# A change to a kernel

A Trainium2 kernel in raw Bass. Each change is traced through the code before it is run; then its result is given, and at the end why.

## The inputs

From the reference program:

~~~python
D_MODEL = 1024
BATCH = 1
SEQ = 256
DEPTH = 1
DEC_BATCH = 1
DEC_SEQ = 512
PAST_LEN = 128
EPS = 1e-6
NEG_INF = -1e30
N_Q_HEADS = 16
N_KV_HEADS = 4
Q_PER_KV = N_Q_HEADS // N_KV_HEADS
HEAD_DIM = 64
ATTN_WIDTH = N_Q_HEADS * HEAD_DIM
KV_WIDTH = N_KV_HEADS * HEAD_DIM
WINDOW = 128
ATTN_BLOCK = 128
ROPE_THETA = 10000.0
D_INNER = 2 * D_MODEL
SSM_HEAD_DIM = 64
N_SSM_HEADS = D_INNER // SSM_HEAD_DIM
N_SSM_GROUPS = 4
HEADS_PER_GROUP = N_SSM_HEADS // N_SSM_GROUPS
D_STATE = 128
BC_WIDTH = N_SSM_GROUPS * D_STATE
CONV_DIM = D_INNER + 2 * BC_WIDTH
CONV_W = 7
CHUNK = 128
N_EXPERT_GROUPS = 4
EXPERTS_PER_GROUP = 8
N_EXPERTS = N_EXPERT_GROUPS * EXPERTS_PER_GROUP
TOP_K = 2
D_EXPERT = 512
ROW_BLOCK = 128
PROJ_SIZES = (ATTN_WIDTH, KV_WIDTH, KV_WIDTH, D_INNER, CONV_DIM, N_SSM_HEADS, N_SSM_HEADS, D_MODEL, D_MODEL)
D_PROJ = sum(PROJ_SIZES)
kernel_name = 'hybrid_swa_ssd_hmoe_encoder'
~~~

The reference program's inputs, by name, type and shape:

~~~text
x_prompt: float32 [1, 256, 1024]
x_sample: float32 [1, 512, 1024]
norm_mix: float32 [1, 1024]
w_in: float32 [1, 1024, 8768]
q_norm: float32 [1, 64]
k_norm: float32 [1, 64]
attn_sink: float32 [1, 16]
conv_w: float32 [1, 7, 3072]
conv_b: float32 [1, 3072]
a_log_fwd: float32 [1, 32]
a_log_bwd: float32 [1, 32]
dt_bias_fwd: float32 [1, 32]
dt_bias_bwd: float32 [1, 32]
d_skip: float32 [1, 32]
ssm_norm: float32 [1, 2048]
w_out_attn: float32 [1, 1024, 1024]
w_out_ssm: float32 [1, 2048, 1024]
w_o: float32 [1, 1024, 1024]
norm_ffn: float32 [1, 1024]
w_router_group: float32 [1, 1024, 4]
b_router_group: float32 [1, 4]
w_router_expert: float32 [1, 1024, 32]
b_router_expert: float32 [1, 32]
w_gate: float32 [1, 32, 1024, 512]
w_up: float32 [1, 32, 1024, 512]
w_down: float32 [1, 32, 512, 1024]
~~~

## The kernel

This version passes the check below. Parts that the changes do not touch are left out, as marked.

~~~python
from contextlib import ExitStack
import concourse.bass as bass
import numpy as np
from concourse import mybir
F32 = mybir.dt.float32
I32 = mybir.dt.int32
F32R = mybir.dt.float32r
ALU = mybir.AluOpType
ACT = mybir.ActivationFunctionType
AX = mybir.AxisListType
P = 128
SEQS = (256, 512)
TOK = sum(SEQS)
NT = TOK // P
FIRST = (0, SEQS[0] // P)
TILES = tuple(n // P for n in SEQS)
D = 1024
KD = D // P
EPS = 1e-6
HQ, HKV, HD = 16, 4, 64
QPK = HQ // HKV
HALF = HD // 2
NQK = HQ + HKV
DI = 2 * D
SG, SH, SP_ = 4, 32, 64
HPG = SH // SG
GW = HPG * SP_
NS = 128
CW = 7
PAD = CW // 2
XBC0 = HQ * HD + 2 * HKV * HD + DI
Z0 = HQ * HD + 2 * HKV * HD
DT0 = XBC0 + DI + 2 * SG * NS
GA0 = DT0 + 2 * SH
GS0 = GA0 + D
GC = (GW + 2 * NS) // P
GCOLS = GW + 2 * NS
RAW = sum(n + 2 * PAD for n in SEQS)
CONV = RAW - 2 * PAD
POS = [t * P + (2 * PAD if t >= FIRST[1] else 0) for t in range(NT)]
NG, NE_G, NEXP = 4, 8, 32
DE = 512
KE = DE // P
CAP = 96
NBLK = -(-TOK // CAP)
NOV = (2 * TOK - 1) // CAP
ZW = D // 4
EARLY = 2
NO_ROW = 4096.0
BIG = 1e30
TINY = 1e-37
RING = 3
FIRST_TILES = (HQ * HD + 2 * HKV * HD + DI) // P
# ... lines 54 to 60 stand in the diff
OUT_PIECE = ATT_PIECE + ATT_SIDES
SSM_PIECE = OUT_PIECE + D // P
ALL_PIECES = SSM_PIECE + DI // P
WIDE = 3 * P
CHUNKS, CHUNK_COLS = 6, 2 * D
C_ID, C_UP, C_LO, C_SU, C_ONE = 0, P, 2 * P, 3 * P, 4 * P
C_R4 = 5 * P
C_R8 = C_R4 + NG
C_EC = C_R8 + NE_G
C_BLK = C_EC + NEXP
NBI = 16
C_NH = C_BLK + NBI
C_SLOT = C_NH + 1
C_TOK = C_SLOT + CAP
C_LATE = C_TOK + 2 * NT
C_MASK = C_LATE
C_COS = C_MASK + WIDE
NPOS = max(SEQS)
C_SIN = C_COS + NPOS
C_MEAN = C_SIN + NPOS
C_SWAP = C_MEAN + NQK * NQK * HD // P
C_SPREAD = C_SWAP + P
C_N = C_SPREAD + NQK * HD
P_GMIX, P_GSSM, P_CONV = 0, KD, KD + DI // P
P_GQK = P_CONV + SG * GC * (CW + 1)
P_N = P_GQK + NQK * HD // P
R_DTB, R_ALOG, R_SKIP, R_SINK = 0, 64, 128, 160
R_BR = 176
R_FFN = R_BR + NG + NEXP
R_N = R_FFN + D
def pack_constants():
    c = np.zeros((P, C_N), np.float32)
    i = np.arange(P)
    c[:, C_ID:C_ID + P] = np.eye(P)
    c[:, C_UP:C_UP + P] = i[:, None] <= i[None, :]
    c[:, C_LO:C_LO + P] = i[:, None] >= i[None, :]
    c[:, C_SU:C_SU + P] = i[:, None] < i[None, :]
    c[:, C_ONE:C_ONE + P] = 1.0
    c[:, C_MASK:C_MASK + P] = np.where(i[None, :] >= i[:, None], 0.0, -BIG)
    c[:, C_MASK + 2 * P:C_MASK + WIDE] = np.where(i[None, :] <= i[:, None], 0.0, -BIG)
    inv = (1.0 / (np.float32(10000.0) ** (np.arange(0, HD, 2, dtype=np.float32) / np.float32(HD)))).astype(np.float32)
    ang = inv[i % HALF, None] * np.arange(NPOS, dtype=np.float32)[None, :]
    c[:, C_COS:C_COS + NPOS] = np.cos(ang)
    c[:, C_SIN:C_SIN + NPOS] = np.where(i[:, None] % HD < HALF, -np.sin(ang), np.sin(ang))
    for n in range(NQK * HD // P):
        c[i, C_MEAN + n * NQK + 2 * n + i // HD] = 1.0 / HD
    c[:, C_SPREAD:C_N] = i[:, None] == np.arange(NQK * HD)[None, :] // HD
    c[:, C_SWAP:C_SWAP + P] = i[:, None] == (i[None, :] ^ HALF)
    c[:, C_R4:C_R4 + NG] = NG - np.arange(NG)
    c[:, C_R8:C_R8 + NE_G] = NE_G - np.arange(NE_G)
    c[:, C_EC:C_EC + NEXP] = CAP * np.arange(NEXP)
    c[:, C_BLK:C_BLK + NBI] = np.arange(NBI)
    c[:, C_NH] = -0.5
    c[:, C_SLOT:C_SLOT + CAP] = np.arange(CAP)
    c[:, C_TOK:C_TOK + 2 * NT] = 1 + i[:, None] + P * np.arange(2 * NT)[None, :]
    return c
class Core:
    pass
def open_stage(core):
    nc, own = core.nc, ExitStack()
    def sb(name, shape, dt=F32):
        return own.enter_context(nc.sbuf_tensor(name, shape, dt))
    def sem(name):
        return own.enter_context(nc.semaphore(name))
    return own, sb, sem
def passing_semaphores(core):
    core.passing = []
    def sem(name):
        core.passing.append(core.nc.alloc_semaphore(name))
        return core.passing[-1]
    return sem
def clear_passed(core, pool):
    for passed in core.passed:
        pool.sem_clear(passed)
def release_passed(core):
    for passed in core.passed:
        core.nc.release_semaphore(passed)
class Pair:
    def __init__(self, sb, name, shape):
        self.high, self.low = sb(f"{name}_high", shape, F32R), sb(f"{name}_low", shape, F32R)
# ... lines 141 to 167 left out
def front(core):
# ... lines 169 to 175 left out
    with own:
        x_all = sb("x_all", [P, NT, D])
        square = sb("norm_square", [P, D])
        mean = sb("norm_mean", [P, NT])
        rstd = sb("norm_rstd", [P, NT])
        h = [sb(f"norm_h{u}", [P, D]) for u in range(2)]
# ... lines 182 to 189 left out
        side = [sb(f"front_side{n}", [P, TOK]) for n in range(FRONT)]
# ... lines 191 to 205 left out
        with nc.Block() as block:
            @block.sync
            def _(sp):
# ... lines 209 to 216 left out
                for n in range(FRONT):
# ... lines 218 to 220 left out
                    if n == FRONT - 2:
# ... lines 222 to 225 left out
                sp.wait_ge(side_out, 16 * FRONT)
            @block.tensor
            def _(pe):
# ... lines 229 to 273 left out
                pe.wait_ge(first_left, FRONT)
# ... lines 275 to 290 left out
            def _(act):
# ... lines 292 to 294 left out
                def squares(t):
                    act.wait_ge(x_in[max(n for n, (t0, _) in enumerate(LOADS) if t0 <= t)], 16)
                    act.activation(square[:, :], x_all[:, t, :], ACT.Square, scale=D ** -0.5,
# ... lines 298 to 314 left out
                for t in range(NT):
# ... lines 316 to 324 left out
                    if 0 < t <= FRONT:
# ... lines 326 to 329 left out
                for n in range(FRONT):
# ... lines 331 to 346 left out
            def _(pool):
                pool.memset(core.zeros[:, :], 0.0)
                pool.sem_inc(core.pieces.split, RING)
                pool.wait_ge(const_in, 16)
                def roots(t):
                    pool.wait_ge(mean_ok, t + 1)
                    rsqrt(core, pool, rstd[:, t:t + 1], mean[:, t:t + 1]).then_inc(rstd_ok, 1)
                for t in range(AHEAD):
                    roots(t)
                for t in range(NT):
                    if t + AHEAD < NT:
                        roots(t + AHEAD)
                    pool.wait_ge(high_ok, 2 * t + 1)
                    at = (slice(None), slice(0, 4), slice(t * P, (t + 1) * P))
                    pool.tensor_tensor(core.h.low[at], hT[0][:, :, :], core.h.high[at].bitcast(F32),
                                       ALU.subtract).then_inc(first_low_ok, 1)
                    if t >= FRONT:
                        lower_piece(pool, core, t - FRONT)
                for n in range(FRONT):
                    lower_piece(pool, core, n + RING)
            @block.vector
            def _(dve):
                def scaled(t):
                    dve.wait_ge(rstd_ok, t + 1)
                    if t >= 2:
                        dve.wait_ge(tr_done, 2 * (t - 1))
                    dve.tensor_scalar(h[t % 2][:, :], x_all[:, t, :], rstd[:, t:t + 1], None,
                                      ALU.mult).then_inc(h_ok, 1)
                dve.wait_ge(core.params_in, 32)
                for t in range(2):
                    scaled(t)
                for t in range(NT):
                    for j in range(2):
                        n = 2 * t + j
                        dve.wait_ge(tr_done, n + 1)
                        if t:
                            dve.wait_ge((first_low_ok, second_low_ok)[j], t)
                        gain = core.feat[:, P_GMIX + 4 * j:P_GMIX + 4 * j + 4]
                        dve.tensor_tensor(hT[j][:, :, :], core.bank[n % 4][:, :].rearrange("p (k t) -> p k t", k=4),
                                          gain.unsqueeze(2).to_broadcast([P, 4, P]), ALU.mult).then_inc(gained, 1)
                    if t + 2 < NT:
                        scaled(t + 2)
                    dve.wait_ge(high_ok, 2 * t + 2)
                    at = (slice(None), slice(4, 8), slice(t * P, (t + 1) * P))
                    dve.tensor_tensor(core.h.low[at], hT[1][:, :, :], core.h.high[at].bitcast(F32),
                                      ALU.subtract).then_inc(second_low_ok, 1)
                    if t == 0:
                        dve.wait_ge(w_high_ok, 1)
                        dve.tensor_tensor(w_pair.low[:, :, :], core.w_dt[:, :, :], w_pair.high[:, :, :].bitcast(F32),
                                          ALU.subtract).then_inc(w_low_ok, 1)
                dve.wait_ge(dt_mm, 1)
                bias = core.row[:, R_DTB:R_DTB + H2].unsqueeze(1).to_broadcast([P, NT, H2])
                dve.tensor_tensor(raw[:, :, :], core.bank[0][:, 0:NT * H2].rearrange("p (t h) -> p t h", t=NT),
                                  bias, ALU.add)
                dve.drain()
                dve.scalar_tensor_tensor(low[:, :, :], raw[:, :, :], -1.0, raw[:, :, :], ALU.mult, ALU.min)\
                    .then_inc(raw_ok, 1)
                dve.wait_ge(soft_ok, 1)
                dve.scalar_tensor_tensor(dt[:, :, :], raw[:, :, :], 0.0, low[:, :, :], ALU.max, ALU.add)
                dve.drain()
                dve.wait_ge(rate_ok, 1)
                dve.scalar_tensor_tensor(a[:, :, :], dt[:, :, :], -1.0,
                                         rate[:, :].unsqueeze(1).to_broadcast([P, NT, H2]),
                                         ALU.mult, ALU.mult).then_inc(a_ok, 1)
                dve.tensor_scalar(tab["log_dt"], dt[:, :, :], TINY, None, ALU.max).then_inc(dt_ok, 1)
                dve.wait_ge(sums_done, 1)
                for d in range(2):
                    psum = core.bank[4][:, d * NT * SH:(d + 1) * NT * SH].rearrange("p (t h) -> p t h", t=NT)
                    dve.tensor_copy(tab["cum"][:, :, d * SH:(d + 1) * SH], psum)
                total = core.bank[7][:, 0:NT * H2].rearrange("p (t h) -> p t h", t=NT)
                dve.tensor_copy(tab["decay"], total)
                dve.drain()
                dve.tensor_copy(tab["reach"], tab["cum"])
                dve.tensor_tensor(tab["to_end"], tab["decay"], tab["cum"], ALU.subtract).then_inc(exp_in_ok, 1)
                for d in range(2):
                    dve.wait_ge(sums_done, 2 + d)
                    dve.tensor_copy(sumT[:, d, 0:4 * P], core.bank[6 - d][0:SH, :])
                    dve.tensor_copy(sumT[:, d, 4 * P:TOK], core.bank[d][0:SH, 0:2 * P])\
                        .then_inc(sumT_ok, 1)
                dve.wait_ge(exp_ok, 1)
                dve.tensor_tensor(tab["to_end"], tab["to_end"], dt[:, :, :], ALU.mult)
TURN = GC + SIDES
# ... lines 429 to 435 stand in the diff
    return XBC0 + DI + (SG * NS if ct > GW // P else 0) + g * NS
def side_column(n):
    return n * P if n < FIRST_TILES else GA0 + (n - FIRST_TILES) * P
def piece_column(n):
    if n < FRONT:
        return side_column(n)
    if n < FRONT + GC:
        return xbc_column(0, n - FRONT)
    g = min((n - FRONT - GC) // TURN, SG - 1)
    at = n - FRONT - GC - TURN * g
    if g < SG - 1:
        return xbc_column(g + 1, XBC_AT.index(at)) if at in XBC_AT else \
            side_column(FRONT + SIDES * g + SIDE_AT.index(at))
    return side_column(FRONT + SIDES * g + at)
class Pieces:
    def __init__(self, core, sb):
        self.raw = [sb(f"w_raw{u}", [P, KD, P]) for u in range(RING)]
        self.pair = [Pair(sb, f"w_w{u}", [P, KD, P]) for u in range(RING)]
        self.loaded, self.rounded, self.split, self.done = core.piece_sems
    def load(self, sp, n, u, columns):
        sp.wait_ge(self.split, n + 1)
        sp.dma_start(self.raw[u][:, :, :], columns).then_inc(self.loaded[u], 16)
    def round(self, act, n, u, turn):
        act.wait_ge(self.loaded[u], 16 * turn + 16)
        act.wait_ge(self.done, 2 * n + 2)
        act.activation(self.pair[u].high[:, :, :], self.raw[u][:, :, :], ACT.Copy).then_inc(self.rounded, 1)
    def lower(self, pool, n, u):
        pool.wait_ge(self.rounded, n + 1)
        pool.tensor_tensor(self.pair[u].low[:, :, :], self.raw[u][:, :, :], self.pair[u].high[:, :, :].bitcast(F32),
                           ALU.subtract).then_inc(self.split, 1)
    def partial(self, pe, u, out, s, rhs, k0, k1):
        lhs = self.parts(u)
        for k in range(k0, k1):
            for m, (a, b) in enumerate(((0, 0), (0, 1), (1, 0))):
                last = pe.matmul(out[:, 0:SEQS[s]], lhs[k][a], rhs[k][b], start=(k == 0 and m == 0),
                                 stop=(k == KD - 1 and m == 2))
        return last
    def ready(self, pe, n):
        pe.wait_ge(self.split, n + RING + 1)
    def finished(self, eng, n, s):
        eng.wait_ge(self.done, 2 * RING + 2 * n + s + 1)
    def multiply(self, pe, u, out, s, rhs):
        products(pe, out[:, 0:SEQS[s]], self.parts(u), rhs).then_inc(self.done, 1)
    def parts(self, u):
        return [(self.pair[u].high[:, k, :], self.pair[u].low[:, k, :]) for k in range(KD)]
def load_piece(sp, core, n):
    core.pieces.load(sp, n, n % RING, core.piece_source(n))
def round_piece(act, core, n):
    core.pieces.round(act, n, n % RING, n // RING)
def lower_piece(pool, core, n):
    core.pieces.lower(pool, n, n % RING)
def tile_parts(pair, s):
    return [(pair.high[:, k, by_sequence(s)], pair.low[:, k, by_sequence(s)]) for k in range(KD)]
def ssd_groups(core):
    nc = core.nc
    own, sb, _ = open_stage(core)
    core.passed = core.passing
    sem = passing_semaphores(core)
    STATES = []
    for d in range(2):
        for s in range(2):
            chunks = list(range(FIRST[s], FIRST[s] + TILES[s]))
            chunks = chunks if d == 0 else chunks[::-1]
            STATES += [(t, d, n == 0) for n, t in enumerate(chunks[:-1])]
    ENTERS = {(t + 1 if d == 0 else t - 1, d): n for n, (t, d, _) in enumerate(STATES)}
    NST = len(STATES)
    NY = NDEC = 3
    TABLES = ("log_dt", "cum", "reach", "to_end", "decay")
    HALVES = ((0, 4), (4, NT - 4))
    assert GC == NT and NT % NY == 0
    with own:
        w = core.pieces
        raw = [sb(f"ssd_conv_in{u}", [P, RAW]) for u in range(2)]
        xc = sb("ssd_xc", [P, GC, CONV])
        xs = sb("ssd_xs", [P, NT, GW])
        b_tok = sb("ssd_b", [P, NT, NS])
        cb = sb("ssd_cb", [P, 2, NT, P])
        decays = [sb(f"ssd_decays{u}", [P, 2, HPG, P]) for u in range(NDEC)]
        x_end = [sb(f"ssd_x_end{u}", [P, GW]) for u in range(2)]
        state = sb("ssd_state", [P, NST, GW])
# ... lines 516 to 537 left out
        def number(g, at):
            return FRONT + GC + TURN * g + at
        def turn(g, at):
            return (FRONT + GC) // RING + TURN // RING * g + at // RING
        def source(g, at):
# ... lines 543 to 546 left out
            return core.w_in_cols((FRONT + SIDES * g + SIDE_AT.index(at)) * P, P)
# ... lines 548 to 552 left out
        with nc.Block() as block:
            @block.sync
            def _(sp):
# ... lines 556 to 561 left out
                def store_side(g, at, n):
                    sp.wait_ge(left, 2 * number(g, at) + 4)
                    sp.dma_start(core.projected[bass.ds((FRONT + SIDES * g + n) * P, P), :], side[:, :]).then_inc(side_out, 16)
# ... lines 565 to 575 left out
                def scan(g, more):
                    sides, xbc = (SIDE_AT, XBC_AT) if more else (range(LAST_SIDES), ())
# ... lines 578 to 582 left out
                    for t in range(NT):
# ... lines 584 to 587 left out
                        for n in (STEP_SIDES if more else LAST_STEP_SIDES)[t]:
# ... lines 589 to 593 left out
                for n in range(2 * RING, FRONT + GC + 2 * RING):
# ... lines 595 to 598 left out
                sp.wait_ge(side_out, 16 * (SSD_SIDES - FRONT))
            @block.tensor
            def _(pe):
# ... lines 602 to 606 left out
                def scan(g, more):
                    sides, xbc = (SIDE_AT, XBC_AT) if more else (range(LAST_SIDES), ())
# ... lines 609 to 647 left out
                    for t in range(NT):
# ... lines 649 to 656 left out
                        step_sides = (STEP_SIDES if more else LAST_STEP_SIDES)[t]
# ... lines 658 to 668 left out
                for n in range(FRONT, FRONT + GC):
# ... lines 670 to 672 left out
            def _(act):
# ... lines 674 to 680 left out
                def leave_side(g, at, n):
                    act.wait_ge(side_out, 16 * (SIDES * g + n))
# ... lines 683 to 696 left out
                def scan(g, more):
                    sides, xbc = (SIDE_AT, XBC_AT) if more else (range(LAST_SIDES), ())
# ... lines 699 to 712 left out
                    for t in range(NT):
# ... lines 714 to 720 left out
                        for n in (STEP_SIDES if more else LAST_STEP_SIDES)[t]:
                            leave_side(g, sides[n], n)
                act.sem_inc(left, 2 + 2 * FRONT)
                act.wait_ge(pads_ok, 1)
                for ct in range(GC):
                    leave(FRONT + ct, ct, ct)
                    round_piece(act, core, FRONT + ct + RING)
# ... lines 728 to 731 left out
            def _(pool):
# ... lines 733 to 757 left out
                def scan(g, more):
                    sides, xbc = (SIDE_AT, XBC_AT) if more else (range(LAST_SIDES), ())
# ... lines 760 to 772 left out
                    for t in range(NT):
# ... lines 774 to 780 left out
                        for n in (STEP_SIDES if more else LAST_STEP_SIDES)[t]:
# ... lines 782 to 785 left out
                for n in range(GC):
                    lower_piece(pool, core, FRONT + n + RING)
                groups(pool, scan)
            @block.vector
            def _(dve):
# ... lines 791 to 873 left out
                tables(0)
                for ct in range(GC):
                    convolve(FRONT + ct, ct)
                dve.drain()
                groups(dve, scan)
    release_passed(core)
def attention(core):
    nc = core.nc
    own, sb, _ = open_stage(core)
    core.passed = core.passing
    sem = passing_semaphores(core)
    NQT, NQKT, NV = HQ * HD // P, NQK * HD // P, HKV * HD // P
    TILE = (*range(NQT, NQKT), *range(NQT))
    SCALE = HD ** -0.5
    GROUPS = [(t, kv) for t in range(NT) for kv in range(HKV)]
    def window(t):
        s = 0 if t < FIRST[1] else 1
        lo, hi = max(FIRST[s], t - 1), min(FIRST[s] + TILES[s] - 1, t + 1)
        return lo, hi - lo + 1
    PLAN = []
    for g, (t, kv) in enumerate(GROUPS):
        PLAN += [("probs", t, kv, QPK * g + c) for c in range(QPK)]
        if kv == 1 and t > 0:
            PLAN += [("out", t - 1, j, 0) for j in range(2)]
    PLAN += [("out", NT - 1, j, 0) for j in range(2)]
    ORDER = {item: n for n, item in enumerate(PLAN)}
    SPLITS = ((0, 0, KD), (1, 0, KD // 2), (1, KD // 2, KD))
    UNITS = [(i, *split) for i in range(ATT_SIDES) for split in SPLITS]
    OPENING = 9
    REST = len(UNITS) - OPENING
    UNITS_AT = [range(OPENING + g * REST // len(GROUPS), OPENING + (g + 1) * REST // len(GROUPS))
                for g in range(len(GROUPS))]
    SIDE_BANK, SWAP_BANK = 6, (4, 0)
    with own:
        side = [sb(f"att_side{u}", [P, TOK]) for u in range(2)]
        buffers = sb("att_buffers", [P, 2 * QPK * WIDE + 4 * WIDE])
        score = [buffers[:, u * QPK * WIDE:(u + 1) * QPK * WIDE].rearrange("p (c w) -> p c w", c=QPK) for u in range(2)]
        pT = [buffers[:, 2 * QPK * WIDE + u * WIDE:2 * QPK * WIDE + (u + 1) * WIDE] for u in range(4)]
        x = [buffers[:, u * TOK:(u + 1) * TOK] for u in range(3)]
        part = [buffers[:, (3 + u) * TOK:(4 + u) * TOK] for u in range(2)]
        o = [sb(f"att_o{u}", [P, HQ * HD]) for u in range(2)]
        top, den = sb("att_top", [P, NT, HQ]), sb("att_den", [P, NT, HQ])
        neg, sunk = sb("att_neg", [P, NT, HQ]), sb("att_sunk", [P, NT, HQ])
        attnT = core.mergedT
        square = [attnT[:, u, :] for u in range(2)]
        k_raw, vx = attnT[:, 2:4, :], attnT[:, 4:6, :]
        mean, rstd = attnT[0:NQK, 6, :], attnT[0:NQK, 7, :]
        late_in, k_in, v_in = sem("att_late_in"), sem("att_k_in"), sem("att_v_in")
        q_in = [sem(f"att_q_in{u}") for u in range(2)]
        sq_ok, mean_mm, mean_ok, root_ok, rstd_ok, spread_mm, x_gained, swapped, cos_ok, x_used = (
            sem("qkv_sq_ok"), sem("qkv_mean_mm"), sem("qkv_mean_ok"), sem("qkv_root_ok"), sem("qkv_rstd_ok"),
            sem("qkv_spread_mm"), sem("qkv_x_gained"), sem("qkv_swapped"), sem("qkv_cos_ok"), sem("qkv_x_used"))
        v_tr, v_ok, k_copied = sem("qkv_v_tr"), sem("qkv_v_ok"), sem("qkv_k_copied")
        left, side_out = sem("att_left"), [sem(f"att_side_out{u}") for u in range(2)]
        s_mm, s_read, top_ok, p_ok, t_mm, t_free, pv_mm, o_ok = (
            sem("att_s_mm"), sem("att_s_read"), sem("att_top_ok"), sem("att_p_ok"), sem("att_t_mm"),
            sem("att_t_free"), sem("att_pv_mm"), sem("att_o_ok"))
        def raw_tile(n):
            return k_raw[:, n - NQT, :] if n >= NQT else core.qk[:, n, :]
        with nc.Block() as block:
            @block.sync
            def _(sp):
                rows = core.projected.rearrange("(n p) t -> p n t", p=P)
                sp.dma_start(k_raw, rows[:, NQT:NQKT, :]).then_inc(k_in, 16)
                for u in range(2):
                    tiles = slice(u * NQT // 2, (u + 1) * NQT // 2)
                    sp.dma_start(core.qk[:, tiles, :], rows[:, tiles, :]).then_inc(q_in[u], 16)
                sp.dma_start(vx, rows[:, NQKT:NQKT + NV, :]).then_inc(v_in, 16)
                def zeros(c):
                    rows = core.y_rows[:, c * ZW:(c + 1) * ZW].rearrange("(b p) z -> p b z", p=P)
                    sp.dma_start(rows, core.zeros[:, :].unsqueeze(1).to_broadcast([P, 2 * NT, ZW]))\
                        .then_inc(core.zero_out, 16)
                for i in range(ATT_SIDES):
                    sp.wait_ge(left, 2 * i + 2)
                    sp.dma_start(core.projected[(SSD_SIDES + i) * P:(SSD_SIDES + i + 1) * P, :], side[i % 2][:, :])\
                        .then_inc(side_out[i % 2], 16)
                    load_piece(sp, core, ATT_PIECE + 2 * RING + i)
                    if i == 0:
                        sp.wait_ge(x_used, NQKT - NQT)
                        for kv in range(HKV):
                            for half in range(2):
                                k = k_raw[HD * (kv % 2):HD * (kv % 2) + HD, kv // 2, :]
                                sp.dma_start(core.k_both[half * HD:(half + 1) * HD, kv, :], k).then_inc(k_copied, 16)
                    if 2 <= i < 2 + D // ZW:
                        zeros(i - 2)
                for u in range(2):
                    sp.wait_ge(side_out[u], 16 * ((ATT_SIDES + 1 - u) // 2))
                sp.wait_ge(k_copied, 2 * HKV * 16)
            @block.tensor
            def _(pe):
                def unit(u):
                    i, s, k0, k1 = UNITS[u]
                    n = ATT_PIECE + i
                    if k0 == 0:
                        if s == 0:
                            core.pieces.ready(pe, n)
                        if i:
                            pe.wait_ge(left, 2 * (i - 1) + s + 1)
                    last = core.pieces.partial(pe, n % RING, core.bank[SIDE_BANK + s], s,
                                               h_parts(core, FIRST[s] * P, SEQS[s]), k0, k1)
                    if k1 == KD:
                        last.then_inc(core.pieces.done, 1)
                def spread(i):
                    if i:
                        pe.wait_ge(x_gained, i)
                    for s in range(2):
                        at = C_SPREAD - C_LATE + TILE[i] * P
                        last = pe.matmul(core.bank[2 + s][:, 0:SEQS[s]], core.late[0:NQK, at:at + P],
                                         rstd[:, by_sequence(s)], start=True, stop=True)
                    last.then_inc(spread_mm, 1)
                def swap(i):
                    pe.wait_ge(x_gained, i + 1)
                    if i >= 2:
                        pe.wait_ge(x_used, i - 1)
                    for s in range(2):
                        last = pe.matmul(core.bank[SWAP_BANK[i % 2] + s][:, 0:SEQS[s]], core.swap,
                                         x[i % 3][:, by_sequence(s)], start=True, stop=True)
                    last.then_inc(swapped, 1)
                def scores(g, heads=range(QPK)):
                    t, kv = GROUPS[g]
                    lo, n = window(t)
                    for c in heads:
                        m = QPK * g + c
                        if m >= 2:
                            pe.wait_ge(s_read, m - 1)
                        half = slice(HD * (c % 2), HD * (c % 2) + HD)
                        pe.matmul(core.bank[m % 2][:, 0:n * P],
                                  core.qk[half, (QPK * kv + c) // 2, t * P:(t + 1) * P],
                                  core.k_both[half, kv, lo * P:(lo + n) * P], start=True, stop=True)\
                            .then_inc(s_mm, 1)
                def values(m):
                    t, kv = GROUPS[m // QPK]
                    head = m % HQ
                    lo, n = window(t)
                    pe.wait_ge(t_free, ORDER["probs", t, kv, m] + 1)
                    if head % 8 == 0 and t >= 1:
                        pe.wait_ge(o_ok, 2 * t - 1 + head // 8)
                    at = (head % 8) * HD
                    for b in range(n):
                        last = pe.matmul(core.bank[4 + head // 8][:, at:at + HD],
                                         pT[m % 4][:, b * P:(b + 1) * P],
                                         core.v[:, lo + b, kv * HD:(kv + 1) * HD], start=(b == 0), stop=(b == n - 1))
                    last.then_inc(pv_mm, 1)
                for u in range(3):
                    unit(u)
                pe.wait_ge(late_in, 16)
                for i, n in enumerate(TILE):
                    pe.wait_ge(sq_ok, i + 1)
                    heads = core.late[:, C_MEAN - C_LATE + n * NQK:C_MEAN - C_LATE + (n + 1) * NQK]
                    for s in range(2):
                        last = pe.matmul(core.bank[s][0:NQK, 0:SEQS[s]], heads, square[i % 2][:, by_sequence(s)],
                                         start=(i == 0), stop=(i == NQKT - 1))
                    last.then_inc(mean_mm, 1)
                pe.wait_ge(v_in, 16)
                for j in range(NV):
                    for t in range(NT):
                        bank, at = (0, t * P) if t < 4 else (1, (t - 4) * P)
                        last = pe.transpose(core.bank[4 - 2 * j + bank][:, at:at + P], vx[:, j, t * P:(t + 1) * P],
                                            core.ident)
                    last.then_inc(v_tr, 1)
                for u in range(3, 6):
                    unit(u)
                pe.wait_ge(v_ok, NV)
                pe.wait_ge(rstd_ok, 1)
                spread(0)
                for i in range(NQKT):
                    if i + 1 < NQKT:
                        spread(i + 1)
# ... lines 1042 to 1230 left out
def outputs(core):
# ... lines 1232 to 1234 left out
    NZ, OUT, NZS, NGATE = DI // P, D // P, 3, 3
# ... lines 1236 to 1470 left out
def mix_and_route(core):
# ... lines 1472 to 1474 left out
    with own:
        wo = sb("mix_wo", [P, KD, D])
        wr = sb("mix_wr", [P, KD, NL])
        gain_ffn = sb("mix_gain", [P, D])
        x = core.x1
        mean, rstd = sb("mix_mean", [P, NT]), sb("mix_rstd", [P, NT])
        h2 = [sb(f"mix_h2_{u}", [P, D]) for u in range(2)]
# ... lines 1482 to 1491 left out
        both, before = sb("r_both", [P, NT, NEXP]), sb("r_before", [P, NT + 1, NEXP])
# ... lines 1493 to 1495 left out
        of_expert = w_o_flat[:, 2 * D:2 * D + 4 * NT * NEXP].rearrange("p (j s) -> p j s", s=2 * NEXP)
# ... lines 1497 to 1506 left out
        with nc.Block() as block:
# ... lines 1508 to 1578 left out
            def _(act):
                for t in range(NT):
# ... lines 1581 to 1583 left out
                    act.activation(h2[t % 2][:, :], x[:, t, :], ACT.Square, scale=D ** -0.5,
# ... lines 1585 to 1716 left out
def experts(core):
# ... lines 1718 to 1727 left out
    with own:
# ... lines 1729 to 1734 left out
        y = [sb(f"e_y{u}", [CAP, D]) for u in range(2)]
# ... lines 1736 to 1899 left out
        with nc.Block() as block:
# ... lines 1901 to 1948 left out
            def _(pool):
                pool.wait_ge(core.zero_out, 16 * (D // ZW))
# ... lines 1951 to 1955 left out
            def _(dve):
# ... lines 1957 to 1969 left out
                for t in range(NT):
                    dve.wait_ge(pair_in[t], 16)
                    for n in range(2):
                        last = dve.tensor_tensor(core.x1[:, t, :], core.x1[:, t, :],
                                                 core.raw[t][:, n * D:(n + 1) * D], ALU.add)
# ... lines 1975 to 1977 left out
def overflow_blocks(core):
    nc = core.nc
    own, sb, sem = open_stage(core)
    with own:
        wg, wu = sb("o_wg", [P, KD, DE]), sb("o_wu", [P, KD, DE])
        wd = sb("o_wd", [P, KE, D])
        h2, total = sb("o_h2", [P, NT, D]), sb("o_total", [P, NT, D])
# ... lines 1985 to 1991 left out
        y = sb("o_y", [CAP, D])
# ... lines 1993 to 2128 left out
def build(nc, d, out_prompt, out_sample, stages=None):
# ... lines 2130 to 2143 left out
    def piece_source(n):
        if n < OUT_PIECE:
            return core.w_in_cols(piece_column(n), P)
        f, c = divmod(n - OUT_PIECE, D // P)
# ... lines 2148 to 2151 left out
    core.h2_rows = nc.dram_tensor("h2_rows", (2 * TOK, D), F32, kind="Internal").ap()
    core.y_rows = nc.dram_tensor("y_rows", (2 * TOK, D), F32, kind="Internal").ap()
    core.projected = nc.dram_tensor("projected", (SIDE_TILES * P, TOK), F32, kind="Internal").ap()
    core.halves = nc.dram_tensor("halves", (D, TOK), F32, kind="Internal").ap()
# ... lines 2156 to 2160 left out
    with ExitStack() as life:
# ... lines 2162 to 2171 left out
        core.zeros = sb("zeros", [P, ZW])
# ... lines 2173 to 2180 left out
        with ExitStack() as moe:
            with ExitStack() as mixer:
# ... lines 2183 to 2213 left out
                core.x1 = sb("x1", [P, NT, D], of=moe)
                core.e_x = [sb(f"e_x{u}", [CAP, D], of=moe) for u in range(2)]
# ... lines 2216 to 2221 left out
def kernel(**inputs):
# ... lines 2223 to 2250 left out
    outs = [nc.dram_tensor(f"out_{n}", (1, s, D), F32, kind="ExternalOutput").ap() for n, s in enumerate(SEQS)]
# ... lines 2252 to 2254 left out
~~~

## The check

Each version is built for the chip and then run in the instruction-level simulator with its race detector on. The run must end, and the outputs must be finite and agree with the reference within bounds. A version can fail by a data race, a semaphore race, a deadlock, NaN or inf, wrong values, a read of memory that it has not written, or a refusal by the build. The simulator fills memory that was never written with NaN and refuses most reads of bytes that still belong to an earlier tile.

## Change 1, to the kernel above

~~~diff
--- before.py
+++ after.py
@@ -54,7 +54,7 @@
 SIDE_TILES = FIRST_TILES + 2 * D // P
 Z_TILE, GA_TILE = (HQ * HD + 2 * HKV * HD) // P, FIRST_TILES
 GS_TILE = GA_TILE + D // P
-FRONT, SIDES, LAST_SIDES = 3, 9, 6
+FRONT, SIDES, LAST_SIDES = 3, 9, 9
 SSD_SIDES = FRONT + (SG - 1) * SIDES + LAST_SIDES
 ATT_SIDES = SIDE_TILES - SSD_SIDES
 ATT_PIECE = SG * GC + SSD_SIDES
@@ -429,7 +429,7 @@
 XBC_AT = (3, 5, 7, 9, 11, 13)
 SIDE_AT = tuple(at for at in range(TURN) if at not in XBC_AT)
 STEP_SIDES = ((3,), (4,), (5,), (6,), (7,), (8,))
-LAST_STEP_SIDES = ((3,), (4,), (5,), (), (), ())
+LAST_STEP_SIDES = ((3,), (4,), (5,), (6,), (7,), (8,))
 def xbc_column(g, ct):
     if ct < GW // P:
         return XBC0 + ct * P + g * GW
~~~

### Trace

1. Hunk one changes `LAST_SIDES` from 6 to 9. This moves `SSD_SIDES`, `ATT_SIDES` and `ATT_PIECE`, and through them the loops of `ssd_groups` and `attention`, the `raw`/`pair` slots, the `projected` rows, and the semaphores `left`, `side_out`, `split`, `done`. Hunk two gives steps 3, 4 and 5 of the last group's `LAST_STEP_SIDES` one side each (6, 7, 8).

2. Constants. `FIRST_TILES` = (1024 + 512 + 2048)/128 = 28, so `SIDE_TILES` = 44. `SSD_SIDES` was 3 + 27 + 6 = 36 and becomes 39. `ATT_SIDES` goes from 8 to 5. GC = 6, so `ATT_PIECE` goes from 24 + 36 = 60 to 63. `OUT_PIECE` stays at 68.

3. Does the piece numbering still name each column once? TURN = 15. The last group starts at 3 + 6 + 45 = 54, and at = 0..8 gives pieces 54..62, with attention taking 63..67. `piece_column(63)` has g = min(54//15, 3) = 3 and at = 9, hence `side_column(39)`. Piece 67 gives side 43, the last. Slots come from n % 3, and 54 % 3 = 63 % 3 = 0, so both stages start on slot 0. Numbering is closed by `return side_column(FRONT + SIDES * g + at)`.

4. Does the last scan index past its tuples? `sides = range(LAST_SIDES)` now has 9 entries and step t = 5 uses n = 8, which exists. The first three sides stand outside `LAST_STEP_SIDES`, and 3 + 6 = 9 matches. The end wait `16 * (SSD_SIDES - FRONT)` = 576 matches 4 × 9 = 36 stores of 16. The step bodies for PE, ACT and Pool are left out, so their bank use at steps 3 to 5 cannot be checked here; nothing printed shows a conflict.

5. Piece loads in attention: `load_piece(sp, core, ATT_PIECE + 2 * RING + i)` covered 66..73 and now covers 69..73. The top is unchanged at 73, so `outputs` finds the same handoff. Pieces 66..68 fall to the ssd stage, whose three added sides would each load one piece two rings ahead (60 + 6 = 66 up to 62 + 6 = 68). The loading line itself is left out.

6. Units in attention: `UNITS` has 5 × 3 = 15 entries, `OPENING` = 9, `REST` = 6. The slices `9 + g*6//24` run from 9 to 15 and cover every unit once. The final waits on `side_out[u]` are 16 × (6//2) = 48 for u = 0 (i = 0, 2, 4) and 16 × (5//2) = 32 for u = 1 (i = 1, 3). Both are met.

7. The same SP loop has other passengers. `if i == 0` still runs and copies k, 8 DMAs against `2 * HKV * 16` = 128. Then `if 2 <= i < 2 + D // ZW: zeros(i - 2)`. ZW = 1024/4 = 256, so D // ZW = 4 and the branch wants i = 2, 3, 4, 5.
 Before, i ran 0..7 and c = 0, 1, 2, 3 were all issued. Now `range(ATT_SIDES)` is 0..4: i = 2 issues c = 0, i = 3 issues c = 1, i = 4 issues c = 2. i = 5 never occurs, so c = 3 is never issued.

8. Who counts these? Each `zeros` ends in `.then_inc(core.zero_out, 16)`, giving 3 × 16 = 48. In `experts`, Pool opens with `pool.wait_ge(core.zero_out, 16 * (D // ZW))`, which is 64. No other printed line increments `zero_out`, and the Trainium skill on DMA engines says a DMA contributes 16 on completion, never more here. The wait for 64 with 48 delivered cannot be met on any schedule. Pool stops at its first instruction of the block, so the block never ends.

9. Secondary effect: columns 768..1023 of `y_rows` would be left unzeroed, a possible read of unwritten DRAM for rows that no expert writes. Pool stands at its wait before any of its later work in that block. The DVE waits on `pair_in[t]`, whose issuer is left out, so whether that read would come earlier is not shown; the missing count is certain either way.

10. Weighing. Numbering, store counts, unit slices and loads agree on the printed lines. The certain fault is the fourth zero DMA lost with the shorter attention loop, leaving Pool in `experts` waiting for 64 at 48. The unseen step bodies in the last ssd scan are a possible earlier trouble, and nothing printed points to one. The forecast is a hang.

Verdict before the run: it deadlocks (chance of passing: 3 in 100).

### Result

The version deadlocked.

~~~text
DeadlockException: Deadlock detected!
simulate(): machine quiescent with 46 timeline(s) still parked — deadlock:
  core 0 I-11642: parked on SemWait { wait: SyncWait { sync_type: semaphore, id: 231, ant_name: Some("e_low_ok"), wait_mode: sem_ge_imm, wait_value: Some(9), wait_reg: None }, receive_overhead_ns: 0 }
  core 0 I-11890: parked on SemWait { wait: SyncWait { sync_type: semaphore, id: 228, ant_name: Some("e_x_in0"), wait_mode: sem_ge_imm, wait_value: Some(32), wait_reg: None }, receive_overhead_ns: 29 }
~~~

## Trying a fix

Steps 7 and 8 found it. The parked waits, `e_low_ok` for 9 and `e_x_in0` for 32, carry names of `experts` and likely hang off Pool's unmet 64 on `zero_out`. The message prints two of 46 timelines, and `zero_out` is not among them.

~~~diff
--- before.py
+++ after.py
@@ -955,6 +955,6 @@
                                 k = k_raw[HD * (kv % 2):HD * (kv % 2) + HD, kv // 2, :]
                                 sp.dma_start(core.k_both[half * HD:(half + 1) * HD, kv, :], k).then_inc(k_copied, 16)
-                    if 2 <= i < 2 + D // ZW:
-                        zeros(i - 2)
+                    if 1 <= i < 1 + D // ZW:
+                        zeros(i - 1)
                 for u in range(2):
                     sp.wait_ge(side_out[u], 16 * ((ATT_SIDES + 1 - u) // 2))
~~~

With `ATT_SIDES` = 5, i = 1, 2, 3, 4 issue c = 0, 1, 2, 3, so `zero_out` reaches 64 and all of `y_rows` is zeroed. `core.zeros` is filled in `front`, so starting one side earlier reads no unwritten bytes. The parked timelines belong to `experts`, which suggests that the earlier stages ran through. The remaining risk is a fault in later left-out code that the stall hid. Chance of passing: 93 in 100.

The patched version passed the check.

The run confirms that the four calls `zeros(0)` to `zeros(3)` at i = 1..4 are enough for the version to pass; it was not run on a chip. The patch cures the fault: it restores both the count of 64 and the zeroing of columns 768..1023, and keeps `LAST_SIDES` = 9. The window fits exactly, so an `ATT_SIDES` below 5 would lose a call again. The try's link from the parked names to Pool's wait is a guess at left-out lines, marked as likely. Its sentence that the parked timelines belong to `experts` says too much: only two of the 46 are printed, and those two are placed there by their names, since their waits stand on left-out lines.

## Why change 1 failed

The rule comes from the code: a wait for at least a count needs increments that add up to it, and the trip count of the loop that issues them is part of that sum. Before the change, `ATT_SIDES` = 8 protected these lines, because i ran past 5. A chip would be harmed too, because no schedule supplies the missing 16 (not run).

The trace in hindsight. The forecast was right. Steps 7 and 8 decided it, and both hold. Steps 4, 5 and 9 rest partly on left-out lines: the last scan's step bodies, the ssd loads of pieces 66..68, and the issuer behind `pair_in[t]`. The patched version keeps `LAST_SIDES` = 9 and differs only in the zeroing, so the doubts of steps 4 and 5 close for the simulator's check. The unzeroed columns of step 9 are gone there, since i = 4 now issues c = 3.

To carry over. When a constant that shortens a loop changes, list every branch inside that loop keyed on its index, and count its increments against every wait on them, in later stages too.
